# A change to a kernel

A Trainium2 kernel in Tile. Each change is traced through the code before it is run; then its result is given, and at the end why.

## The inputs

From the reference program:

~~~python
D_MODEL = 1024
BATCH = 1
SEQ = 1024
DEPTH = 1
N_MEM = 256
EPS = 1e-6
NEG_INF = -1e30
D_FF = 2816
N_HEADS_A = 8
D_QK = 64
D_V = 64
Q_LORA = 256
KV_LORA = 256
N_IDX = 4
D_IDX = 64
TOPK_MAX = 256
Q_BLOCK = 128
CONV_CH = 512
CONV_WIDTH = 31
N_HEADS_M = 4
D_HEAD_M = 128
N_BRANCH = 3
SPLITS = (Q_LORA, KV_LORA, D_IDX, N_IDX, 2 * CONV_CH, N_HEADS_M * D_HEAD_M, N_BRANCH * D_MODEL)
D_IN = sum(SPLITS)
kernel_name = "hybrid_dsa_conformer_memory_block"
_drawn_inputs = setup_inputs
def setup_inputs(seed: int = 0) -> dict:
    key = jax.random.key(seed)
    ks = iter(jax.random.split(key, 40))
    def dense(shape, fan_in):
        return jax.random.normal(next(ks), (DEPTH,) + shape, jnp.float32) * (fan_in ** -0.5)
    def gain(n):
        return 1.0 + 0.02 * jax.random.normal(next(ks), (DEPTH, n), jnp.float32)
    def bias(n):
        return 0.02 * jax.random.normal(next(ks), (DEPTH, n), jnp.float32)
    x = jax.random.normal(next(ks), (BATCH, SEQ, D_MODEL), jnp.float32)
    mem = jax.random.normal(next(ks), (BATCH, N_MEM, D_MODEL), jnp.float32)
    return {
        "x": x, "mem": mem,
        "ffn1_pre_g": gain(D_MODEL), "ffn1_post_g": gain(D_MODEL),
        "ffn1_w_gu": dense((D_MODEL, 2 * D_FF), D_MODEL), "ffn1_w_down": dense((D_FF, D_MODEL), D_FF),
        "mix_pre_g": gain(D_MODEL), "mix_post_g": gain(D_MODEL),
        "w_in": dense((D_MODEL, D_IN), D_MODEL),
        "q_norm_g": gain(Q_LORA), "kv_norm_g": gain(KV_LORA),
        "w_uq": dense((Q_LORA, N_HEADS_A * D_QK), Q_LORA),
        "w_uk": dense((KV_LORA, N_HEADS_A, D_QK), KV_LORA),
        "w_uv": dense((KV_LORA, N_HEADS_A, D_V), KV_LORA),
        "w_idx_q": dense((Q_LORA, N_IDX * D_IDX), Q_LORA),
        "idx_ln_g": gain(D_IDX), "idx_ln_b": bias(D_IDX),
        "w_dsa_o": dense((N_HEADS_A * D_V, D_MODEL), N_HEADS_A * D_V),
        "w_dw": dense((CONV_WIDTH, CONV_CH), CONV_WIDTH), "b_dw": bias(CONV_CH),
        "conv_ln_g": gain(CONV_CH), "conv_ln_b": bias(CONV_CH),
        "w_conv_out": dense((CONV_CH, D_MODEL), CONV_CH),
        "mem_norm_g": gain(D_MODEL),
        "w_mem_kv": dense((D_MODEL, 2 * N_HEADS_M * D_HEAD_M), D_MODEL),
        "w_mem_o": dense((N_HEADS_M * D_HEAD_M, D_MODEL), N_HEADS_M * D_HEAD_M),
        "w_out": dense((D_MODEL, D_MODEL), D_MODEL),
        "ffn2_pre_g": gain(D_MODEL), "ffn2_post_g": gain(D_MODEL),
        "ffn2_w_gu": dense((D_MODEL, 2 * D_FF), D_MODEL), "ffn2_w_down": dense((D_FF, D_MODEL), D_FF),
    }
def setup_inputs(seed=0):
    import zlib
    import numpy as np
    out = dict(_drawn_inputs(seed))
    spreads = {}
    factors = {'ffn1_pre_g': 2.982,
     'ffn1_post_g': 4.151,
     'mix_post_g': 11.235,
     'q_norm_g': 4.911,
     'kv_norm_g': 8.0,
     'idx_ln_g': 5.5,
     'idx_ln_b': 5.389,
     'conv_ln_g': 29.592,
     'conv_ln_b': 34.56,
     'mem_norm_g': 8.0,
     'ffn2_pre_g': 23.153,
     'ffn2_post_g': 33.824,
     'b_dw': 5.812}
    for name, (base, spread) in spreads.items():
        noise = np.random.default_rng([zlib.crc32(name.encode()), seed]).standard_normal(out[name].shape)
        drawn = base * np.exp(spread * noise) if base else spread * noise
        out[name] = __import__('jax').numpy.asarray(drawn.astype(out[name].dtype))
    for name, factor in factors.items():
        out[name] = (out[name] * factor).astype(out[name].dtype)
    return out
~~~

## The kernel

This version passes the check below. Parts that the changes do not touch are left out, as marked.

~~~python
from collections import deque
from contextlib import ExitStack
import concourse.bass as bass
import concourse.tile as tile
from concourse import mybir
from concourse.masks import make_identity
F32 = mybir.dt.float32
F32R = mybir.dt.float32r
BF16 = mybir.dt.bfloat16
F16 = mybir.dt.float16
I32 = mybir.dt.int32
AF = mybir.ActivationFunctionType
OP = mybir.AluOpType
AX = mybir.AxisListType
PSUM = bass.MemoryType.PSUM
P = 128
T = 1024
D = 1024
NT = T // P
KT = D // P
FF = 2816
NF = FF // P
NMEM = 256
EPS = 1e-6
NEG = -1e30
TOPK = 256
SLOTS = 50
C_U, C_QM, C_G = 580, 1604, 2116
H_A, DH = 8, 64
TAPS = 31
FIRST = TOPK // P
# ... lines 32 to 38 stand in the diff
class Kern:
    def __init__(self, ctx, tc, A, out):
        self.tc, self.nc, self.A, self.out = tc, tc.nc, A, out
        nc = self.nc
        self.const = ctx.enter_context(tc.tile_pool(name="const", bufs=1))
        self.small = ctx.enter_context(tc.tile_pool(name="small", bufs=4))
        self.R = ctx.enter_context(tc.tile_pool(name="blocks", bufs=1))
        ps = ctx.enter_context(tc.tile_pool(name="psum", bufs=1, space=PSUM))
        self.free_slots, self.owner, self.rings = deque(range(SLOTS)), {}, {}
# ... lines 48 to 53 stand in the diff
        self.x2 = dram("x2_spill", [T, D])
        self.sig = dram("gate_spill", [3, KT, P, T])
        self.qk = dram("qk_spill", [8, 2, P, T])
        self.vs = dram("v_spill", [NT, P, 1024])
        self.qm = dram("qm_spill", [4, P, T])
        self.mkv = dram("mkv_spill", [2, P, T])
        self.br = dram("branch_spill", [4, 2, P, T])
    def blk(self, name, shape, dt=F32):
        i = self.free_slots.popleft()
        t = self.R.tile(list(shape), dt, name=name, tag=f"s{i}")
        self.owner[id(t)] = (i, t)
        return t
    def free(self, *tiles, first=False):
        for t in tiles:
            if isinstance(t, (list, tuple)):
                self.free(*t, first=first)
            elif t is not None:
                (self.free_slots.appendleft if first else self.free_slots.append)(self.owner.pop(id(t))[0])
    def ring(self, **kw):
        for name, k in kw.items():
            self.rings[name] = deque(self.free_slots.popleft() for _ in range(k))
    def drop(self, *names, first=False):
        for n in names:
            (self.free_slots.extendleft if first else self.free_slots.extend)(self.rings.pop(n))
    def rt(self, ring, name, shape, dt=F32):
        q = self.rings[ring]
        i = q.popleft()
        q.append(i)
# ... lines 82 to 87 stand in the diff
        return j if len(shape) == 2 else j.rearrange("p (a b) -> p a b", a=shape[1])
    def banks(self, **kw):
        self.bk = {n: deque(v) for n, v in kw.items()}
    def bank(self, group):
        q = self.bk[group]
        i = q.popleft()
        q.append(i)
        return self.pt[:, i] if isinstance(i, int) else self.pt[:, i[0]:i[0] + len(i)]
    def split(self, hi, lo, raw):
        self.nc.scalar.activation(hi, raw, AF.Copy)
        self.nc.vector.tensor_sub(lo, raw, hi.bitcast(F32))
    def weight(self, name, src, shape, ring="w", raw="wr"):
        raw = self.rt(raw, name + "r", shape)
        self.nc.sync.dma_start(raw, src)
        if ring:
            hi, lo = self.rt(ring, name + "h", shape, F32R), self.rt(ring, name + "l", shape, F32R)
        else:
            hi, lo = self.blk(name + "h", shape, F32R), self.blk(name + "l", shape, F32R)
        self.split(hi, lo, raw)
        return hi, lo
    def mm3(self, out, a, b, start, stop):
        mm = self.nc.tensor.matmul
        self.first = mm(out, a[0], b[0], start=start, stop=False)
        mm(out, a[0], b[1], start=False, stop=False)
        return mm(out, a[1], b[0], start=False, stop=stop)
    def bcast(self, name, *vecs):
        t = self.blk(name, [P, 1024])
        o = 0
        for v in vecs:
            n = v.shape[0]
            self.nc.sync.dma_start(t[:, o:o + n], v[None, :].to_broadcast([P, n]))
            o += n
        return t
# ... lines 121 to 134 stand in the diff
        self.run(self.norm_then_T(*a))
    def norm_then_T(self, x, g, xh, xl, col, kk, tp_group):
        nc = self.nc
        r = self.rms(x, D)
        xn = self.rt("xt", "xn", [P, D])
        nc.vector.scalar_tensor_tensor(xn, x, r, g, op0=OP.mult, op1=OP.mult)
        self.filled = None
        yield
        for k in range(0, KT, 4):
            tp = self.bank(tp_group).rearrange("p (a b) -> p a b", a=4)
            for q in range(4):
                tr = nc.tensor.transpose(tp[:, q], xn[:, (k + q) * P:(k + q + 1) * P], self.ident)
                if k == q == 0:
                    self.behind(tr, self.filled)
            for q in range(0, 4, kk):
                b = (k + q) // kk
                self.split(xh[b][:, :, col:col + P], xl[b][:, :, col:col + P], tp[:, q:q + kk])
    def new_x(self):
        return [[self.blk("xh", [P, 2, 512], F32R) for _ in range(4)],
                [self.blk("xl", [P, 2, 512], F32R) for _ in range(4)]]
    def xs(self, X, c, k, lo=0, n=512):
        return tuple(X[c][s][k // 2][:, k % 2, lo:lo + n] for s in range(2))
    def post(self, t, y, gpost, c, resid, dest):
        nc = self.nc
        xo = self.rt("xt", "xres", [P, D])
        nc.sync.dma_start(xo, resid[t * P:(t + 1) * P])
        r = self.rms(y, D)
        t1 = y if len(y.shape) == 2 else self.rt("xt", "t1", [P, D])
# ... lines 163 to 221 stand in the diff
        for k in range(KT):
            w, q = W[k // per], k % per
            self.mm3(pc[:, :n], self.xs(X, c, k, s, P), (w[0][:, q], w[1][:, q]), k == 0, k == KT - 1)
        return pc
    def lat_out(self, n, t, tp):
        c, s = t // 4, (t % 4) * P
        if t % 4 == 0:
            self.S.setdefault(n, []).append((self.blk(n + "h", [P, 2, 512], F32R), self.blk(n + "l", [P, 2, 512], F32R)))
        hi, lo = self.S[n][c]
        tv = tp[:, :256].rearrange("p (a b) -> p a b", a=2)
        self.split(hi[:, :, s:s + P], lo[:, :, s:s + P], tv)
    def latents(self, X):
        nc, A, S = self.nc, self.A, self.S
        W = A["w_in"]
        w0 = [self.weight("w", W[k * P:(k + 4) * P, 0:256].rearrange("(k p) f -> p k f", p=P), [P, 4, 256], None, "wr2") for k in (0, 4)]
        gl = self.bcast("glat", A["q_norm_g"], A["kv_norm_g"])
        ln = self.const.tile([P, 2], F32, name="idxln")
        for s in range(2):
            nc.sync.dma_start(ln[s * 64:(s + 1) * 64, 0:1], A["idx_ln_g"][:, None])
            nc.sync.dma_start(ln[s * 64:(s + 1) * 64, 1:2], A["idx_ln_b"][:, None])
        S["widx"] = self.const.tile([P, NT, 4], F32, name="widx")
        self.ring(cn=2)
        for t in range(NT):
            pc = self.lat_in(X, t, w0, 4, 256)
            r = self.rms(pc[:, :256], 256, "lq")
            cn = self.rt("cn", "cn", [P, 512])
            nc.vector.scalar_tensor_tensor(cn[:, :256], pc[:, :256], r, gl[:, :256], op0=OP.mult, op1=OP.mult)
            tp = self.bank("tpc")
            for q in range(2):
                nc.tensor.transpose(tp[:, q * P:(q + 1) * P], cn[:, q * P:(q + 1) * P], self.ident)
            self.lat_out("cq", t, tp)
            yield 2.8
        self.free(w0)
        w1 = [self.weight("w", W[k * P:(k + n) * P, 256:580].rearrange("(k p) f -> p k f", p=P), [P, n, 324], None, "wr2")
              for k, n in ((0, 3), (3, 3), (6, 2))]
        S["ki"] = (self.blk("kih", [P, T], F32R), self.blk("kil", [P, T], F32R))
        for t in range(NT):
            pc = self.lat_in(X, t, w1, 3, 324)
            ki = pc[:, 256:320]
            st = self.sm("lst", 3)
            nc.scalar.activation(self.junk((P, 256)), pc[:, :256], AF.Square, accum_out=st[:, 0:1])
            nc.vector.tensor_scalar(self.junk((P, 64), "v"), ki, 1.0, None, op0=OP.mult, op1=OP.add, accum_out=st[:, 2:3])
            mu = self.sm("lmu", 2)
            nc.vector.tensor_scalar_mul(mu[:, 0:1], st[:, 2:3], -1.0 / 64)
            nc.vector.tensor_scalar_mul(mu[:, 1:2], st[:, 2:3], -2.0 / 64)
            nc.scalar.activation(self.junk((P, 64)), ki, AF.Square, bias=mu[:, 1:2], scale=2.0, accum_out=st[:, 1:2])
# ... lines 268 to 273 left out
            tp = self.bank("tpc")
# ... lines 275 to 277 left out
            ts = slice(t * P, (t + 1) * P)
# ... lines 279 to 290 left out
    def index_q(self):
        nc, A, S = self.nc, self.A, self.S
        w = self.weight("wiq", A["w_idx_q"].rearrange("(k p) f -> p k f", p=P), [P, 2, 256], None, "wr2")
        qi = S["qi"] = [self.blk("qi", [P, T], F32R) for _ in range(4)]
        for c in range(2):
            for m in range(2):
                pq = self.proj64(w, m, S["cq"], c, "one")
                cs = slice(c * 512, c * 512 + 512)
# ... lines 299 to 304 left out
    def scores(self):
        nc, S = self.nc, self.S
        qi = S["qi"]
        self.ring(rl=2)
        sc = S["sc"] = []
# ... lines 310 to 333 left out
    def topk(self):
        nc, S = self.nc, self.S
        V = nc.vector
        sc = S["sc"]
        ns = [(i + 1) * P for i in SEL]
# ... lines 339 to 343 left out
        col = {q: z for z, q in enumerate(order)}
# ... lines 345 to 350 left out
        cnt, kth, goal, sg, ge, gi = cst("cnt"), cst("kth"), cst("goal"), cst("sg"), cst("ge"), cst("gi", I32)
# ... lines 352 to 381 left out
        lo, hi, cy = cst("lo", I32), cst("hi", I32), cst("cy", I32)
        V.tensor_scalar(lo, ti, 0xFFFF, None, op0=OP.bitwise_and)
        V.tensor_scalar(lo, lo, 1, None, op0=OP.add)
        V.tensor_scalar(hi, ti, 16, None, op0=OP.logical_shift_right)
        V.tensor_scalar(cy, lo, 16, None, op0=OP.logical_shift_right)
        V.tensor_tensor(hi, hi, cy, op=OP.add)
        V.tensor_scalar(lo, lo, 0xFFFF, None, op0=OP.bitwise_and)
        V.scalar_tensor_tensor(ci, hi, 16, lo, op0=OP.logical_shift_left, op1=OP.bitwise_or)
# ... lines 390 to 400 left out
        self.ring(tk=2)
# ... lines 402 to 444 left out
    def run(self, gen):
        for _ in gen:
            pass
    def gate(self, X, b, f):
        self.run(self.stored(X, C_G + b * D + f * P, self.sig[b, f], AF.Sigmoid))
# ... lines 450 to 462 left out
    def conv_consts(self):
        nc, A = self.nc, self.A
        raw = self.blk("taps", [P, 512])
# ... lines 466 to 469 left out
        tp = self.pt[:, 7].rearrange("p (a b) -> p a b", a=4)
# ... lines 471 to 481 left out
        self.free(u, first=True)
        return a
    def conv_norm(self, acc):
        nc = self.nc
        yt = [self.blk("yt", [P, 2, 512]) for _ in range(4)]
        st = self.const.tile([P, 3, NT], F32, name="cnst")
        y = lambda t: yt[t // 2][:, t % 2]
        for t in range(NT):
            tp = self.bank("cn")
# ... lines 491 to 499 left out
        for c in range(2):
            for t in range(4 * c, 4 * c + 4):
                nc.vector.tensor_scalar(y(t), y(t), st[:, 1, t:t + 1], r[:, t:t + 1], op0=OP.add, op1=OP.mult)
            for m in range(4):
# ... lines 504 to 508 left out
                cs = slice(c * 512, c * 512 + 512)
# ... lines 510 to 512 left out
    def mem_kv(self):
        nc, A, S = self.nc, self.A, self.S
        xs = []
# ... lines 516 to 547 left out
    def mem_attn(self):
        nc, S = self.nc, self.S
        K = self.weight("mk", self.mkv[0].rearrange("p (a b) -> p a b", a=4), [P, 4, NMEM], None, "wr2")
        V = self.weight("mv", self.mkv[1].rearrange("p (a b) -> p a b", a=2), [P, 2, 512], None, "wr2")
        sc = 128 ** -0.5
        self.ring(mq=2, pm=2, pT=2, st2=1)
        self.filled = None
        def scores(h, c):
            raw = self.rt("wr2", "qmr", [P, 512])
# ... lines 557 to 560 left out
            sm = self.sm("msm", 4)
            mx = self.sm("mmx", 4)
            for t2 in range(2):
                ps = self.bank("ms").rearrange("p (a b) -> p a b", a=2)
                for e in range(2):
                    ts = slice((2 * t2 + e) * P, (2 * t2 + e + 1) * P)
# ... lines 567 to 577 left out
        def values(h, c, p):
# ... lines 579 to 581 left out
            for mt in range(2):
                tp = self.bank("mt")
                for t in range(4):
                    tr = nc.tensor.transpose(tp[:, t * P:(t + 1) * P], p[:, t, mt * P:(mt + 1) * P], self.ident)
# ... lines 586 to 612 left out
    def qkv(self):
        nc, A, S = self.nc, self.A, self.S
        w = self.weight("wuv", A["w_uv"].rearrange("(k p) h d -> p k (h d)", p=P), [P, 2, 512], None, "wr2")
        self.ring(st2=2)
        for t in range(NT):
            s = self.rt("st2", "vst", [P, H_A, 2, DH], F32R)
            c, ts = t // 4, slice((t % 4) * P, (t % 4 + 1) * P)
# ... lines 620 to 626 left out
        for z, (n, pat, src) in enumerate((("w_uq", "(k p) f -> p k f", "cq"), ("w_uk", "(k p) h d -> p k (h d)", "ckv"))):
# ... lines 628 to 640 left out
        V = []
# ... lines 642 to 649 left out
    def behind(self, ins, *before):
        for b in before:
            if b is not None:
                self.tc.add_manual_dep(ins.ins, b.ins.name, mybir.DependencyInfo(
                    mybir.DependencyClass.NoSync, mybir.DependencyReason.DATA), reason="order")
    def attn(self):
# ... lines 656 to 658 left out
        self.filled = None
        for c in range(2):
            if c:
                self.banks(s=[(0, 1)], tp=[2, 3, 4], po=[5], fl=[6, 7])
            for h in range(H_A):
# ... lines 664 to 666 left out
                K = self.rt("qk", "K", [P, (4 * c + 4) * P], F32R)
# ... lines 668 to 686 left out
    def weights_of(self, Q, K, i0):
        nc = self.nc
        sc = DH ** -0.5
        pair = []
        for i in (i0, i0 + 1):
# ... lines 692 to 694 left out
            ps = self.bank("s")
            ps = (ps[:, None] if len(ps.shape) == 2 else ps)[:, :ng, :n2]
# ... lines 697 to 705 left out
            sm = self.sm("asm", 1)
# ... lines 707 to 711 left out
    def weigh(self, h, g, i0, pair, V, ob, qk):
# ... lines 713 to 717 left out
        first = True
        def values():
            nonlocal first
            pT, n, k2 = todo.popleft()
            for d in range(2):
                kt = 2 * k2 + d
                w = min(256, n - 256 * d)
                for z in (1, 0):
                    mm = nc.tensor.matmul(po[:, g * 256 + 256 - w:g * 256 + 256], V[k2][:, d * 4 + h % 4], pT[:, z, 256 * d:256 * d + w],
                                          start=kt == 0 and z == 1, stop=kt == i0 + 1 and z == 0)
                    if first:
                        self.behind(mm, self.filled)
                        first = False
        nb = i0 // 2 + 1
        for k2 in range(nb):
            tp = self.bank("tp")
            tiles = [(kt, r) for kt in (2 * k2, 2 * k2 + 1) for r in range(2) if kt <= i0 + r]
            for q, (kt, r) in enumerate(tiles):
                tr = nc.tensor.transpose(tp[:, q * P:(q + 1) * P], pair[r][:, kt * P:(kt + 1) * P], self.ident)
# ... lines 737 to 755 left out
    def branch(self, get, w, b, halves=(0, 1), last=None, group="fl"):
        nc, part = self.nc, self.S["part"]
        lo, nh = halves[0] * 512, len(halves) * 512
        first = not part
        for f2 in range(KT // 2):
            wt = self.weight("wo", w[:, f2 * 256:(f2 + 1) * 256].rearrange("(k p) f -> p k f", p=P), [P, 4, 256])
            for q in range(2):
# ... lines 763 to 767 left out
                for c in halves:
                    py = self.bank(group)
                    cs = slice(c * 512 - lo, c * 512 - lo + 512)
                    pr = part[f][:, c * 512:c * 512 + 512]
                    for k in range(4):
                        self.filled = self.mm3(py, (wt[0][:, k, q * P:(q + 1) * P], wt[1][:, k, q * P:(q + 1) * P]), get(k, c), k == 0, k == 3)
                        if k == 1:
                            yield 1.3
                    nc.vector.tensor_mul(pr if first else s[:, cs], py, s[:, cs])
                    if last:
                        nc.gpsimd.tensor_add(s[:, cs], s[:, cs], pr)
                        mb = self.blk("mg", [P, 2, 512], F32R)
                        self.split(mb[:, 0], mb[:, 1], s[:, cs])
                        last[c].append(mb)
                    elif not first:
                        nc.gpsimd.tensor_add(pr, s[:, cs], pr)
                    if c != halves[-1]:
                        yield 1.3
                yield 1.3
    def warm_up(self):
        nc = self.nc
        w = self.blk("warm", [P, 2, 512], F16)
        a, b = w[:, 0], w[:, 1]
        nc.vector.memset(a, 0.5)
        nc.vector.memset(b, 0.25)
        for i in range(12):
            nc.tensor.matmul(self.pt[:, 6], (a, b)[i % 2][:, :P], b, start=True, stop=True)
        for i in range(12):
            nc.tensor.matmul(self.pt[:, 7, :256], (a, b)[i % 2][:, :P], b[:, :256], start=True, stop=True)
        self.free(w)
    def mix(self, lead, fill, ratio):
        done = want = 0.0
        for cost in lead:
            want += cost * ratio
            while done < want:
                n = next(fill, None)
                if n is None:
                    break
                done += n
    def build(self):
        nc, A, S = self.nc, self.A, self.S
        warm = self.const.tile([P, 1], F32, name="warm")
        nc.vector.memset(warm, 1.0)
        nc.scalar.activation(warm, warm, AF.Sqrt)
        self.ring(wr=3, xt=6, w=9)
# ... lines 813 to 849 stand in the diff
        for q in G["ahead"]:
            self.run(q)
        self.drop("w", "st")
        self.ring(w=4, st=2, acc=1, wr2=2)
        self.conv_consts()
        u, ends = [], []
        def early():
            yield from self.latents(X)
            self.index_q()
            yield 5.2
            yield from self.qkv()
            yield from self.scores()
        def heavy():
            for m in range(4):
                u.append(self.glu(X, m))
                yield 20.8
            for h in range(AHEAD, 4):
                self.run(self.mem_q(X, h))
                yield 10.4
            todo = [(b, f) for b in (0, 2, 1) for f in range(KT)]
            for b, f in todo[:-4]:
                self.gate(X, b, f)
                yield 10.4
            ends.extend(self.stored(X, C_G + b * D + f * P, self.sig[b, f], AF.Sigmoid) for b, f in todo[-4:])
            for e in ends[:2]:
                next(e)
            yield 0.0
        fill = heavy()
        self.banks(pc=[0, 1, 2], tpc=[3, 4], fl=[5, 6, 7], two=[(0, 1), (2, 3)], one=[3, 4])
        self.mix(early(), fill, FILL_E)
        self.banks(fl=[5, 6, 7], ms=[0, 1], mt=[2, 3], mo=[4])
        self.mix(self.mem_attn(), fill, FILL_M)
        self.drop("wr2")
        self.banks(fl=[4, 5, 6, 7])
        for _ in fill:
# ... lines 885 to 887 left out
        self.drop("acc", first=True)
        acc = [self.conv(m, u[m]) for m in range(4)]
        self.banks(cn=[0, 1, 2, 3], fl=[4, 5, 6, 7])
        cn = self.conv_norm(acc)
        self.ring(qk=4)
        next(cn)
        for e in ends[:-2]:
            self.run(e)
        for _ in range(2):
            for e in ends[-2:]:
                next(e)
        self.free(X[0])
        cb = next(cn)
        self.ring(p=4, pT=3)
        for e in ends[-2:]:
            self.run(e)
        self.drop("w", "st", "wr")
        self.free(X[1])
        self.ring(wr=2, w=4, st=2)
        self.banks(s=[0, 1], tp=[2, 3, 4], po=[5], fl=[6, 7])
        M = [[], []]
        O = S["O"] = []
        S["part"] = []
        y_a = lambda c, group: self.branch(lambda k, c: (O[4 * c + k][:, 0], O[4 * c + k][:, 1]), A["w_dsa_o"], 0, (c,), M, group)
        def outputs():
            half = lambda B: lambda k, c: tuple(x[:, c * 512:c * 512 + 512] for x in B[k])
            yield from self.branch(half(cb), A["w_conv_out"], 1)
            self.free(*cb)
            om = [tuple(self.blk("om", [P, T], F32R) for _ in range(2)) for _ in range(4)]
            for h in range(4):
                for r in range(2):
                    nc.sync.dma_start(om[h][r].bitcast(F32), self.br[h, r])
            yield from self.branch(half(om), A["w_mem_o"], 2)
            self.free(*om)
            yield from y_a(0, "fl")
            self.free(O[:4])
        fill = outputs()
        self.mix(self.attn(), fill, 1.0)
        for _ in fill:
            pass
        self.drop("qk", "p", "pT", "wr", "st", "w")
        self.ring(wr=3, w=6, st=3)
        self.free(S["packs"])
        self.banks(two=[(0, 1), (2, 3)], tp=[4, 5, 6, 7], one=[4, 5, 6, 7])
        for _ in y_a(1, "one"):
            pass
        self.free(O[4:], S["part"])
        self.drop("w", "st")
# ... lines 936 to 949 stand in the diff
                    mb = M[c][k]
                    cs = slice(n * 512, n * 512 + 512)
                    self.filled = self.mm3(py[:, n], (mb[:, 0, s], mb[:, 1, s]), (wo[k][0][:, cs], wo[k][1][:, cs]), k == 0, k == KT - 1)
# ... lines 953 to 969 stand in the diff
    "w_uk": (256, 8, 64), "w_uv": (256, 8, 64), "w_idx_q": (256, 256), "idx_ln_g": (64,), "idx_ln_b": (64,), "w_dsa_o": (512, D),
    "w_dw": (TAPS, 512), "b_dw": (512,), "conv_ln_g": (512,), "conv_ln_b": (512,), "w_conv_out": (512, D), "mem_norm_g": (D,),
    "w_mem_kv": (D, D), "w_mem_o": (512, D), "w_out": (D, D), "ffn2_pre_g": (D,), "ffn2_post_g": (D,), "ffn2_w_gu": (D, 2 * FF),
    "ffn2_w_down": (FF, D),
}
def emit(tc, A, out):
    with ExitStack() as ctx:
        Kern(ctx, tc, A, out).build()
def kernel(**inputs):
    import numpy as _np
    import concourse.bacc as _bacc
    from concourse.bass_utils import run_bass_kernel_spmd as _run
    nc = _bacc.Bacc("TRN2", target_bir_lowering=False, num_devices=1)
    arrays, A = {}, {}
    for name, shape in _SHAPES.items():
        a = _np.ascontiguousarray(_np.asarray(inputs[name]).reshape(shape))
        arrays[f"in_{name}"] = a
        A[name] = nc.dram_tensor(f"in_{name}", shape, F32, kind="ExternalInput").ap()
    out = nc.dram_tensor("out_0", (T, D), F32, kind="ExternalOutput").ap()
    with tile.TileContext(nc) as tc:
        emit(tc, A, out)
    r = _run(nc, [arrays], core_ids=[0])
    return r.results[0]["out_0"].reshape(1, T, D)
~~~

## The check

Each version is built for the chip and then run in the instruction-level simulator with its race detector on. The run must end, and the outputs must be finite and agree with the reference within bounds. A version can fail by a data race, a semaphore race, a deadlock, NaN or inf, wrong values, a read of memory that it has not written, or a refusal by the build. The simulator fills memory that was never written with NaN and refuses most reads of bytes that still belong to an earlier tile. Tile gives a tile its slot at its first write; tiles of one tag take their slots in the order in which the code first writes them, while other ready work may be reordered; a deadlock over slots is found when the kernel is built.

## Change 1, to the kernel above

~~~diff
--- before.py
+++ after.py
@@ -32,7 +32,7 @@
 FILL_E = 0.7
 FILL_M = 1.7
 FILL_A = (0.7, 0.7)
-LATE = 3
+NP = NF // 2
 AHEAD = 3
 ON_ACT = (1, 2, 3, 5)
 SEL = list(range(FIRST, NT))
@@ -48,6 +48,10 @@
         self.pt = ps.tile([P, 8, 512], F32, name="banks")
         self.ident = self.const.tile([P, P], F32, name="ident")
         make_identity(nc, self.ident)
+        self.ones = self.const.tile([P, P], BF16, name="ones")
+        nc.vector.memset(self.ones, 1.0)
+        self.scal = self.const.tile([P, 96], F32, name="scal")
+        self.zcol = self.ncol = 0
         self.S = {}
         dram = lambda name, shape, dt=F32: tc.dram_tile(shape, dt, name=name)
         self.x1 = dram("x1_spill", [T, D])
@@ -82,6 +86,12 @@
         return self.R.tile(list(shape), dt, name=name, tag=f"s{i}")
     def sm(self, name, n, dt=F32, bufs=4):
         return self.small.tile([P, n], dt, name=name, tag=name, bufs=bufs)
+    def one(self, n=1, dt=F32):
+        if self.ncol + n > 96:
+            self.ncol = 0
+        t = self.scal[:, self.ncol:self.ncol + n]
+        self.ncol += n
+        return t if dt == F32 else t.bitcast(dt)[:, :n]
     def junk(self, shape, e="a"):
         n = shape[-1] if len(shape) == 2 else shape[1] * shape[2]
         j = self.small.tile([P, 1024], BF16, name="junk" + e, tag="junk" + e, bufs=1)[:, :n]
@@ -121,14 +131,14 @@
     def rstd(self, ss, n, name):
         nc = self.nc
         w = ss.shape[1]
-        v = self.sm(name + "v", w)
+        v = self.sm(name + "v", w) if w > 1 else self.one()
         nc.vector.tensor_scalar(v, ss, 1.0 / n, EPS, op0=OP.mult, op1=OP.add)
         nc.scalar.activation(v, v, AF.Sqrt)
-        r = self.sm(name + "i", w)
+        r = self.sm(name + "i", w) if w > 1 else self.one()
         nc.vector.reciprocal(r, v)
         return r
     def rms(self, x, n, name="rn"):
-        ss = self.sm(name + "s", 1)
+        ss = self.one()
         self.nc.scalar.activation(self.junk(x.shape), x, AF.Square, accum_out=ss)
         return self.rstd(ss, n, name)
     def norm_T(self, *a):
@@ -163,59 +173,83 @@
         t1v = t1 if len(y.shape) == 2 else t1.rearrange("p (a b) -> p a b", a=2)
         gv = gpost if len(y.shape) == 2 else gpost.rearrange("p (a b) -> p a b", a=2)
         nc.vector.scalar_tensor_tensor(t1v, y, r, gv, op0=OP.mult, op1=OP.mult)
-        nc.vector.scalar_tensor_tensor(xo, t1, c, xo, op0=OP.mult, op1=OP.add)
+        if c:
+            nc.vector.scalar_tensor_tensor(xo, t1, c, xo, op0=OP.mult, op1=OP.add)
+        else:
+            nc.gpsimd.tensor_add(xo, t1, xo)
         nc.sync.dma_start(dest[t * P:(t + 1) * P], xo)
         return xo
-    def ffn(self, X, w_gu, w_dn, done, xt):
+    def pow2(self, bits, name, up, back):
+        V = self.nc.vector
+        q = self.one(dt=I32)
+        V.tensor_scalar(q, bits, 24, 23, op0=OP.logical_shift_right, op1=OP.logical_shift_left)
+        s, v = self.one(), self.one()
+        V.tensor_scalar(s.bitcast(I32), q, -1.0, float(up << 23), op0=OP.mult, op1=OP.add)
+        V.tensor_scalar(v.bitcast(I32), q, float(back << 23), None, op0=OP.add)
+        return s, v
+    def gain_scale(self, g, name):
+        V = self.nc.vector
+        m = self.one()
+        V.tensor_tensor_reduce(out=self.junk((P, D), "v"), in0=g, in1=g, scale=1.0, scalar=0.0, op0=OP.mult, op1=OP.max, accum_out=m)
+        s, v = self.pow2(m.bitcast(I32), name, 197, 57)
+        V.tensor_scalar_mul(g, g, s)
+        return v
+    def square(self, ss, x):
+        self.nc.scalar.activation(self.junk(x.shape), x, AF.Square, accum_out=ss)
+    def frob(self, ss, name):
+        b = self.one(dt=BF16)
+        self.nc.vector.tensor_add(b, ss[:, 0:1], ss[:, 1:2])
+        self.zcol = (self.zcol + 1) % 16
+        z = self.pt[:, 7, self.zcol:self.zcol + 1]
+        self.nc.tensor.matmul(z, self.ones, b, start=True, stop=True)
+        return self.pow2(z.bitcast(I32), name, 202, 52)
+    def split_s(self, hi, lo, raw, s):
+        self.nc.scalar.activation(hi, raw, AF.Copy, scale=s)
+        self.nc.vector.scalar_tensor_tensor(lo, raw, s, hi, op0=OP.mult, op1=OP.subtract)
+    def x_block(self, X, *names):
+        for n in names:
+            X[n] = (self.blk("xh", [P, 4, 512], F16), self.blk("xl", [P, 4, 512], F16))
+    def x_rows(self, X, names, rows, col, tp_group):
         nc = self.nc
-        self.banks(two=[(0, 1), (2, 3)], one=[4, 5, 6, 7])
-        self.ring(h=4, sg=2)
-        y = [self.blk("y", [P, D]) for _ in range(NT)]
-        late = []
-        def down(t, parts, j):
-            s = slice((t % 4) * P, (t % 4 + 1) * P)
-            for c in range(2):
-                cs = slice(c * 512, c * 512 + 512)
-                py = self.bank("one")
-                for z, (hT, wd) in enumerate(parts):
-                    h = hT[t // 4]
-                    self.mm3(py, (h[:, 0, s], h[:, 1, s]), (wd[0][:, cs], wd[1][:, cs]), z == 0, z == len(parts) - 1)
-                if j == 0:
-                    nc.vector.tensor_copy(y[t][:, cs], py)
-                else:
-                    nc.vector.tensor_add(y[t][:, cs], py, y[t][:, cs])
-        for j in range(NF):
-            if j == NF - LATE:
-                self.drop("h")
-            w = [self.weight("w", w_gu[:, o + j * P:o + (j + 1) * P].rearrange("(k p) f -> p k f", p=P), [P, KT, P])
-                 for o in (0, FF)]
-            hT = []
-            for c in range(2):
-                pg = self.bank("two")
-                for g in range(2):
-                    for k in range(KT):
-                        self.mm3(pg[:, g], (w[g][0][:, k], w[g][1][:, k]), self.xs(X, c, k), k == 0, k == KT - 1)
-                sg = self.rt("sg", "sg", [P, 2, 512])
-                nc.scalar.activation(sg[:, 0], pg[:, 0], AF.Silu)
-                nc.vector.tensor_mul(sg[:, 1], pg[:, 1], sg[:, 0])
-                h = self.rt("h", "h", [P, 2, 512], F32R) if j < NF - LATE else self.blk("h", [P, 2, 512], F32R)
-                self.split(h[:, 0], h[:, 1], sg[:, 1])
-                hT.append(h)
-            wd = self.weight("wd", w_dn[j * P:(j + 1) * P], [P, D], "w" if j < NF - LATE else None)
-            if j < NF - LATE:
-                for t in range(NT):
-                    down(t, [(hT, wd)], j)
-            else:
-                late.append((hT, wd))
-        self.free(X, first=True)
-        self.drop("sg", "w")
-        self.ring(xt=xt)
-        for t in range(NT):
-            down(t, late, j)
-            if t % 4 == 3:
-                self.free([p[0][t // 4] for p in late])
-            done(t, y[t])
-        self.free([p[1] for p in late])
+        first = True
+        for n, r in zip(names, rows):
+            tp = self.bank(tp_group).rearrange("p (a b) -> p a b", a=4)
+            for q in range(4):
+                tr = nc.tensor.transpose(tp[:, q], r[:, q * P:(q + 1) * P], self.ident)
+                if first:
+                    self.behind(tr, self.filled)
+                    first = False
+            hi, lo = (X[n][s][:, :, col:col + P] for s in range(2))
+            nc.scalar.activation(hi, tp, AF.Copy)
+            nc.vector.tensor_sub(lo, tp, hi)
+    def x_tile(self, X, kept, t, x, g, tp_group, e):
+        V = self.nc.vector
+        r = self.rms(x, D)
+        col = t % 4 * P
+        if t < 4:
+            xn = self.blk("xk", [P, D])
+            kept.append(xn)
+        else:
+            xn = self.rt("xt", "xn", [P, D])
+        V.scalar_tensor_tensor(xn, x, r, g, op0=OP.mult, op1=OP.mult)
+        self.filled = None
+        if t < 4:
+            if t == 0:
+                self.x_block(X, "00", "10")
+            yield
+            self.x_rows(X, ("00", "10"), (xn[:, :512], xn[:, 512:]), col, tp_group)
+            return
+        if t == 4:
+            self.x_block(X, "T2", "T3", "T1", "T4", "11")
+        a, (blo, bhi) = kept[t - 4], (xn[:, :512], xn[:, 512:])
+        u, v = self.rt("xt", "tu", [P, 2, 512]), self.rt("xt", "tv", [P, 2, 512])
+        e.tensor_sub(u[:, 0], blo, a[:, :512])
+        e.tensor_sub(u[:, 1], bhi, u[:, 0])
+        e.tensor_sub(v[:, 0], bhi, blo)
+        e.tensor_sub(v[:, 1], a[:, 512:], u[:, 1])
+        self.free(a)
+        yield
+        self.x_rows(X, ("T2", "T3", "T1", "T4", "11"), (u[:, 1], v[:, 0], u[:, 0], v[:, 1], bhi), col, tp_group)
     def lat_in(self, X, t, W, per, n):
         pc = self.bank("pc")
         c, s = t // 4, (t % 4) * P
@@ -813,37 +847,42 @@
         self.banks(tp=[4, 5, 6, 7], fl=[0, 1, 2, 3])
         self.warm_up()
         self.mem_kv()
-        X = [self.new_x(), self.new_x()]
-        g = None
+        self.drop("w")
+        X, kept, g = {}, [], None
         for t in range(NT):
             x = self.rt("xt", "x", [P, D])
             nc.sync.dma_start(x, A["x"][t * P:(t + 1) * P])
-            g = g or self.bcast("gpre", A["ffn1_pre_g"])
-            c = t // 4
-            self.norm_T(x, g, X[c][0], X[c][1], (t % 4) * P, 2, "tp")
+            if t == 0:
+                g = self.bcast("gpre", A["ffn1_pre_g"])
+                F = Ffn(self, X, self.gain_scale(g, "xg"), A["ffn1_w_gu"], A["ffn1_w_down"])
+            self.run(self.x_tile(X, kept, t, x, g, "tp", nc.gpsimd))
+            if t == 3:
+                F.begin(0)
+        F.begin(1)
         self.free(g)
-        self.drop("xt")
+        self.drop("xt", "wr")
         G = {}
         X2 = [None, None]
         def head(t, y):
             if t == 0:
                 G["post"] = self.bcast("gpost", A["ffn1_post_g"])
+                nc.vector.tensor_scalar_mul(G["post"], G["post"], 0.5)
                 G["pre"] = self.bcast("gpre", A["mix_pre_g"])
                 self.banks(one=[4, 5], tp=[0, 1, 2, 3], fl=[6, 7])
-                self.ring(w=2 * AHEAD, st=AHEAD)
+                self.ring(wr=3, w=2 * AHEAD, st=AHEAD)
                 G["ahead"] = [self.mem_q(X2, h) for h in range(AHEAD)]
                 for q in G["ahead"]:
                     next(q)
             c = t // 4
             if t % 4 == 0:
                 X2[c] = self.new_x()
-            x1 = self.post(t, y, G["post"], 0.5, A["x"], self.x1)
+            x1 = self.post(t, y, G["post"], None, A["x"], self.x1)
             self.free(y)
             self.norm_T(x1, G["pre"], X2[c][0], X2[c][1], (t % 4) * P, 2, "tp")
             if t == NT - 1:
                 for q in G["ahead"]:
                     next(q)
-        self.ffn(X, A["ffn1_w_gu"], A["ffn1_w_down"], head, 4)
+        F.run(head, 4)
         X = X2
         self.free(G["post"], G["pre"])
         self.drop("xt")
@@ -936,14 +975,15 @@
         wo = [self.weight("wout", A["w_out"][k * P:(k + 1) * P], [P, D], None) for k in range(KT)]
         gpost = self.bcast("gpost", A["mix_post_g"])
         g = self.bcast("gpre", A["ffn2_pre_g"])
-        self.ring(xt=4)
-        X = [self.new_x(), None]
+        F = Ffn(self, {}, self.gain_scale(g, "xg"), A["ffn2_w_gu"], A["ffn2_w_down"])
+        self.drop("wr")
+        self.ring(xt=5)
+        kept = []
         nt = None
         for t in range(NT):
             c, s = t // 4, slice((t % 4) * P, (t % 4 + 1) * P)
             if t == 4:
                 self.free(M[0])
-                X[1] = self.new_x()
             py = self.bank("two")
             for k in range(KT):
                 for n in range(2):
@@ -953,17 +993,228 @@
             if nt:
                 self.run(nt)
             x2 = self.post(t, py, gpost, 1.0, self.x1, self.x2)
-            nt = self.norm_then_T(x2, g, X[c][0], X[c][1], (t % 4) * P, 2, "tp")
+            nt = self.x_tile(F.X, kept, t, x2, g, "tp", nc.vector)
             next(nt)
+            if t == NT - 2:
+                F.begin(0)
+        self.free(M[1], wo)
+        F.begin(1)
         self.run(nt)
-        self.free(M[1], wo, g, gpost)
+        self.free(g, gpost)
         self.drop("xt")
-        self.ring(w=9)
         def tail(t, y):
             if t == 0:
                 G["post"] = self.bcast("gpost", A["ffn2_post_g"])
-            self.post(t, y, G["post"], 0.5, self.x2, self.out)
-        self.ffn(X, A["ffn2_w_gu"], A["ffn2_w_down"], tail, 6)
+                nc.vector.tensor_scalar_mul(G["post"], G["post"], 0.5)
+            self.post(t, y, G["post"], None, self.x2, self.out)
+        F.run(tail, 6)
+class Ffn:
+    def __init__(self, K, X, ivx, w_gu, w_dn):
+        self.K, self.nc, self.X, self.ivx, self.w_gu, self.w_dn = K, K.nc, X, ivx, w_gu, w_dn
+        self.raw, self.ss, self.sums, self.sc, self.w, self.ht, self.y = {}, {}, {}, {}, {}, {}, []
+        self.pb = deque(range(7))
+    def load(self, g, p):
+        K = self.K
+        r = self.raw[g, p] = [K.blk("w" + g, [P, 1024]) for _ in range(2)]
+        for q in range(2):
+            if g == "d":
+                src = self.w_dn[(2 * p + q) * P:(2 * p + q + 1) * P]
+                self.nc.sync.dma_start(r[q], src)
+            else:
+                o = (0 if g == "g" else FF) + 2 * p * P
+                src = self.w_gu[q * 512:(q + 1) * 512, o:o + 256].rearrange("(k p) f -> p k f", p=P)
+                self.nc.sync.dma_start(r[q].rearrange("p (k f) -> p k f", k=4), src)
+    def square(self, g, p):
+        K, V = self.K, self.nc.gpsimd
+        r = self.raw[g, p]
+        ss = self.ss[g, p] = K.one(2)
+        for q in range(2):
+            K.square(ss[:, q:q + 1], r[q])
+        if g != "d":
+            lo, hi = (x.rearrange("p (k f) -> p k f", k=4) for x in r)
+            a, b = (K.blk("ws", [P, 2, 4, P]) for _ in range(2))
+            self.sums[g, p] = (a, b)
+            V.tensor_add(a[:, 0], lo[:, :, P:], hi[:, :, P:])
+            V.tensor_sub(a[:, 1], a[:, 0], lo[:, :, :P])
+            V.tensor_sub(b[:, 0], lo[:, :, :P], lo[:, :, P:])
+            V.tensor_sub(b[:, 1], hi[:, :, :P], a[:, 1])
+    def scale(self, g, p):
+        K = self.K
+        s, v = K.frob(self.ss.pop((g, p)), "f" + g)
+        if g in "gu":
+            self.nc.vector.tensor_mul(v, v, self.ivx)
+        self.sc[g, p] = s, v
+    def split(self, g, p):
+        K = self.K
+        s = self.sc[g, p][0]
+        r = self.raw.pop((g, p))
+        if g == "d":
+            w = [K.blk("wds", [P, 2, 1024], F16) for _ in range(2)]
+            for q in range(2):
+                K.split_s(w[q][:, 0], w[q][:, 1], r[q], s)
+            K.free(r)
+            self.w[g, p] = w
+            return
+        lo, hi = (x.rearrange("p (k f) -> p k f", k=4) for x in r)
+        a, b = self.sums.pop((g, p))
+        t0 = K.blk("wt0", [P, 2, 4, P], F16)
+        t1 = K.blk("wt1", [P, 2, 4, 256], F16)
+        ta, tb = (K.blk("wts", [P, 2, 2, 4, P], F16) for _ in range(2))
+        K.split_s(t0[:, 0], t0[:, 1], lo[:, :, :P], s)
+        K.split_s(ta[:, 0], ta[:, 1], a, s)
+        K.split_s(t1[:, 0], t1[:, 1], hi, s)
+        K.split_s(tb[:, 0], tb[:, 1], b, s)
+        self.w[g, p] = {"00": t0, "01": t1[:, :, :, :P], "11": t1[:, :, :, P:], "S1": ta[:, :, 0], "S2": ta[:, :, 1],
+                        "S3": tb[:, :, 0], "S4": tb[:, :, 1], "all": (t0, t1, ta, tb)}
+        K.free(r, a, b)
+    PRODUCTS = {1: ("00", "00"), 6: ("S2", "T2"), 7: ("S3", "T3"), 5: ("S1", "T1"), 2: ("01", "10"), 4: ("11", "T4"), 3: ("S4", "11")}
+    def bank(self):
+        i = self.pb.popleft()
+        self.pb.append(i)
+        return self.K.pt[:, i]
+    def quad(self, g, p, sink):
+        K, V = self.K, self.nc.vector
+        tm = [K.blk("tm", [P, 2, 512]) for _ in range(2)]
+        p1, u2, u3, t4 = (tm[i][:, j] for i in range(2) for j in range(2))
+        w = self.w[g, p]
+        def do(*ns):
+            for n in ns:
+                wn, xn = self.PRODUCTS[n]
+                wv, xv = w[wn], self.X[xn]
+                b = self.bank()
+                for k in range(4):
+                    K.mm3(b, (wv[:, 0, k], wv[:, 1, k]), (xv[0][:, k], xv[1][:, k]), k == 0, k == 3)
+                if n == 1:
+                    self.nc.scalar.activation(p1, b, AF.Copy)
+                elif n == 6:
+                    V.tensor_add(u2, b, p1)
+                elif n == 7:
+                    V.tensor_add(u3, b, u2)
+                elif n == 5:
+                    V.tensor_add(u2, b, u2)
+                    sink(1, 1, b, u3, t4)
+                elif n == 2:
+                    sink(0, 0, b, p1, p1)
+                elif n == 4:
+                    sink(1, 0, b, u3, u3)
+                elif n == 3:
+                    sink(0, 1, b, u2, u2)
+                    K.free(tm, w["all"])
+                    del self.w[g, p]
+        return do
+    def gate(self, p):
+        K, nc = self.K, self.nc
+        sil = self.sil = [K.blk("sil", [P, 2, 512]) for _ in range(2)]
+        iv = self.sc.pop(("g", p))[1]
+        def sink(j, c, ps, add, tmp):
+            o = sil[j][:, c]
+            nc.vector.tensor_add(o, ps, add)
+            nc.scalar.activation(o, o, AF.Silu, scale=iv)
+        return self.quad("g", p, sink)
+    def up(self, p):
+        K, nc = self.K, self.nc
+        sil, left = self.sil, [2, 2]
+        iv = self.sc.pop(("u", p))[1]
+        ss = self.ss["h", p] = K.one(2)
+        def sink(j, c, ps, add, tmp):
+            o = sil[j][:, c]
+            nc.vector.tensor_add(tmp, ps, add)
+            nc.vector.scalar_tensor_tensor(o, tmp, iv, o, op0=OP.mult, op1=OP.mult)
+            left[j] -= 1
+            if not left[j]:
+                K.square(ss[:, j:j + 1], sil[j].rearrange("p a b -> p (a b)"))
+        self.raw["h", p] = sil
+        return self.quad("u", p, sink)
+    def split_h(self, p):
+        K = self.K
+        s = self.sc["h", p][0]
+        r = self.raw.pop(("h", p))
+        h = self.ht[p] = [K.blk("h", [P, 2, 1024], F16) for _ in range(2)]
+        for q in (1, 0):
+            K.split_s(h[q][:, 0], h[q][:, 1], r[q].rearrange("p a b -> p (a b)"), s)
+        K.free(r)
+    def down(self, p, ts):
+        K, V = self.K, self.nc.vector
+        if ts[0] == 0:
+            iv = K.one()
+            V.tensor_mul(iv, self.sc.pop(("h", p))[1], self.sc.pop(("d", p))[1])
+            self.iv = iv
+        iv, h, w = self.iv, self.ht[p], self.w["d", p]
+        for t in ts:
+            if p == 0:
+                self.y.append(K.blk("y", [P, D]))
+            s = slice(t * P, (t + 1) * P)
+            for c in range(2):
+                cs = slice(c * 512, c * 512 + 512)
+                py = self.bank()
+                for q in range(2):
+                    K.mm3(py, (h[q][:, 0, s], h[q][:, 1, s]), (w[q][:, 0, cs], w[q][:, 1, cs]), q == 0, q == 1)
+                if p == 0:
+                    V.tensor_scalar_mul(self.y[t][:, cs], py, iv)
+                else:
+                    V.scalar_tensor_tensor(self.y[t][:, cs], py, iv, self.y[t][:, cs], op0=OP.mult, op1=OP.add)
+        if ts[-1] == NT - 1:
+            K.free(h, w)
+            del self.ht[p], self.w["d", p]
+    def begin(self, part):
+        if part == 0:
+            self.load("g", 0)
+            self.load("u", 0)
+        elif part == 1:
+            for g in "gu":
+                self.square(g, 0)
+                self.scale(g, 0)
+                self.split(g, 0)
+    def run(self, done, xt):
+        K = self.K
+        self.load("d", 0)
+        self.load("g", 1)
+        for p in range(NP):
+            more = p + 1 < NP
+            G = self.gate(p)
+            if p == 0:
+                U = self.up(p)
+                for n in (1, 2):
+                    G(n)
+                    U(n)
+                G(6, 7, 5, 4, 3)
+            else:
+                G(1, 6, 7)
+                self.scale("h", p - 1)
+                self.split_h(p - 1)
+                G(5, 2, 4, 3)
+            if more:
+                self.square("g", p + 1)
+                self.load("u", p + 1)
+                self.scale("g", p + 1)
+                self.split("g", p + 1)
+                if p + 2 < NP:
+                    self.load("g", p + 2)
+            self.square("d", p)
+            if p and more:
+                self.down(p - 1, range(NT))
+            if p == 0:
+                U(6, 7, 5, 4, 3)
+            else:
+                U = self.up(p)
+                U(1, 6, 7, 5, 2, 4, 3)
+            if more:
+                self.square("u", p + 1)
+            self.scale("d", p)
+            self.split("d", p)
+            if more:
+                self.load("d", p + 1)
+                self.scale("u", p + 1)
+                self.split("u", p + 1)
+        K.free(*(self.X[n] for n in self.X), first=True)
+        self.down(p - 1, range(5))
+        self.scale("h", p)
+        self.split_h(p)
+        self.down(p - 1, range(5, NT))
+        K.ring(xt=xt)
+        for t in range(NT):
+            self.down(p, [t])
+            done(t, self.y[t])
 _SHAPES = {
     "x": (T, D), "mem": (NMEM, D), "ffn1_pre_g": (D,), "ffn1_post_g": (D,), "ffn1_w_gu": (D, 2 * FF), "ffn1_w_down": (FF, D),
     "mix_pre_g": (D,), "mix_post_g": (D,), "w_in": (D, 5188), "q_norm_g": (256,), "kv_norm_g": (256,), "w_uq": (256, 512),
~~~

### Trace

1. Hunks in order.
- Constants: `LATE` replaced by `NP = NF // 2` = 11.
- `__init__`: const tiles `ones` (256 B per partition), `scal` (96 fp32 columns, 384 B), counters `zcol`, `ncol`.
- `one()`: hands out columns of `scal`, restarting at 0 when `self.ncol + n > 96`.
- `rstd`/`rms`: width-1 statistics move from the `small` pool to `one()`.
- `post`: `c` may be None, then a GpSimd add.
- New helpers `pow2`, `gain_scale`, `frob` (bank 7, columns 0–15), `split_s`, `x_block`, `x_rows`, `x_tile`; old `ffn` removed.
- `build`: x tiles go into `X` dicts of fp16 pairs; `Ffn` objects; rings `wr`, `xt`, `w` dropped and remade.
- Class `Ffn`: loads, weight sums, seven products per quad, banks 0–6, scale columns from `one()`.

2. Space. The `scal` and `ones` tiles add 640 B, while several width-1 `small` tags with 4 bufs vanish. The change is small, and the total cannot be formed from the printed lines.

3. Does the slot deque run dry in FFN 1? Each split weight tile is 4096 B: `[P, 2, 4, 256]` F16 is 2048 × 2. At the start of trip p=2: X 14, y 8, split g 4, split u 4, sil 2, wds 2, raw d 2, raw g 2 = 38. `tm` and `sil` make 42; `split_h` takes 2 for a peak of 44 and frees 2; the gate end frees 6; the sums and `load("u", 3)` reach 40; `split` peaks at 44. Below 50.

4. FFN 2 is tighter. M 16, wo 16, gpost and g 2, xt 5, X "00" and "10" 4, kept 4 = 47. At t=4 `self.free(M[0])` leaves 39, and `x_block` of five names takes 10: 49; `self.free(a)` follows. By t=6 three kept blocks are gone, 46, and `F.begin(0)` takes 4: 50 exactly. `SLOTS = 50` holds it, provided the unseen lines hold no further slot.

5. Are the exponent tricks right? `q` is floor(E/2) << 23. For `frob`, s has exponent field 202 − floor(E/2) and v has 52 + floor(E/2); they sum to 254, so s·v = 1. The products with −1.0 and the multiples of 2^23 are exact in fp32. For a weight block of 256 × 1024 entries of variance 1/1024, the sum is about 256, E = 135, s = 2^8: entries fit fp16. The gain pair 197 and 57 also sums to 254.

6. Products. p1 = W00·X00; sums S1 = lo1+hi1 (a0), S2 = a0−lo0, S3 = lo0−lo1, S4 = hi0−a1, with T1..T4 made in `x_tile`. Outputs (0,0)=p1+p2, (1,1)=u3+p5, (1,0)=u3 + W11·T4, (0,1)=u2+p3. With T4 = a1−u1, where u1 = T2, the signs follow Winograd's form. Each bank's group opens with start at k=0 and closes at k=3, and TensorE order holds within it.

7. Bank 7. `frob` issues a one-column matmul with start=True. `Ffn.bank` uses 0–6 only, so no open group is cleared there. During `begin(1)` bank 7 also belongs to `tp`, whose transposes do not accumulate. The moving and stationary operands are both bf16, output fp32; VectorE alone reads `z`. Legal.

8. Now the lifetime of `one()` columns. A column is reused after 96 are handed out. Tile orders the overwrite after the earlier reads in program order, but a later read in program order sees the new contents. Which values live longer than one lap? `ss`, `s` and `v` of a pair live about one trip. `self.iv` lives within one `down` pair. `self.ivx`, however, is stored once in `Ffn.__init__` and is read by every `scale` of g and u: `self.nc.vector.tensor_mul(v, v, self.ivx)`.

9. How many columns are drawn? Per steady trip: `scale("h")` 4 (b, q, s, v); g `square` 2 + `scale` 4; d `square` 2; `iv` 1; h sums 2; u `square` 2; d `scale` 4; u `scale` 4: 25. Eleven pairs draw well over 200, so the counter must lap.

10. Positions, taking `mem_kv` to draw 6 (two norms; its lines are left out). `gain_scale`: m=6, q=7, s=8, v=9, so `ivx` is column 9. Eight `x_tile` calls draw 3 each: 34. `begin(1)` draws 12: 46. Trip p=0: h sums 48, g1 54, d0 square 56, u1 square 58, d0 scale 62, u1 scale 66. Trip p=1 adds 25: 91. Trip p=2: `scale("h", 1)` takes 91–94, `ncol` 95; `square("g", 3)` asks for 2, 97 > 96, so `ncol` becomes 0 and takes 0–1; g3 scale 2–5; `square("d", 2)` 6–7; `iv` 8; then `ss = self.ss["h", p] = K.one(2)` in `up(2)` takes 9 and 10.

11. Does anything restore column 9? `K.square(ss[:, j:j + 1], ...)` writes the per-partition sum of h² there. Later in the same trip `self.scale("u", 3)` multiplies `v` by `self.ivx`, which is now that sum instead of a small power of two. No line copies `ivx` out or draws it again. A different `mem_kv` count only moves the meeting point: a lap covers every column up to 94, and only the last one can be skipped on a pair request.

12. Is it finite? In FFN 1 the sum is roughly 1e4 and the true `ivx` near 2^-5, so up 3 is too large by about 1e5 to 1e6, and gates 4 to 6 likewise. h reaches about 1e12 to 1e13, its squared sum about 1e30, below the fp32 limit. `frob` bounds scaled h below 2^12, so fp16 does not overflow. On the next lap, g7's `v` lands at 9 itself and is squared in place, giving a tiny factor: still finite. `post` then normalises y, which is dominated by the corrupted pairs, so x1 is finite and wrong.

13. In FFN 2 the same lap occurs, with larger gains (23.153), so an overflow there is possible; the column position depends on omitted lines. The wrong factor in FFN 1 comes first in any case.

14. Other suspicions, briefly. `kept[t - 4]` is written at t<4 before its read. `tensor_tensor_reduce` with op1 max has an fp32 accumulator; whether the builder refuses it, the Trainium skill does not say.

15. Weighing: the overwritten `ivx` is certain on every schedule, since it follows from program order, and it raises no race or unwritten read, because the column belongs to one const tile that was written. Finite but wrong outputs are forecast, with overflow in FFN 2 a lesser possibility.

Verdict before the run: it gives wrong values (chance of passing: 4 in 100).

### Result

The version produced NaN or inf.

~~~text
NonfiniteError: dt.float32@sil_14776_set:[[1024, 128], [1, 1024]]_acted has 33368 nonfinite elements, 25.457763671875%
~~~

## Trying a fix

Steps 8 to 11 found it: `ivx` is overwritten, and repeated laps likely push `sil` to the 33368 nonfinite elements. It needs a column outside the ring. Separately, `U(2)` stores into `p1` before `U(6)` reads it in pair 0; the scratch `t4` mends that.

~~~diff
--- before.py
+++ after.py
@@ -88,5 +88,5 @@
         return self.small.tile([P, n], dt, name=name, tag=name, bufs=bufs)
     def one(self, n=1, dt=F32):
-        if self.ncol + n > 96:
+        if self.ncol + n > 95:
             self.ncol = 0
         t = self.scal[:, self.ncol:self.ncol + n]
@@ -194,5 +194,7 @@
         s, v = self.pow2(m.bitcast(I32), name, 197, 57)
         V.tensor_scalar_mul(g, g, s)
-        return v
+        keep = self.scal[:, 95:96]
+        V.tensor_copy(keep, v)
+        return keep
     def square(self, ss, x):
         self.nc.scalar.activation(self.junk(x.shape), x, AF.Square, accum_out=ss)
@@ -1095,5 +1097,5 @@
                     sink(1, 1, b, u3, t4)
                 elif n == 2:
-                    sink(0, 0, b, p1, p1)
+                    sink(0, 0, b, p1, t4)
                 elif n == 4:
                     sink(1, 0, b, u3, u3)
~~~

Column 95 is never handed out again, and the second network writes it only after the last read of the first. The ring loses one column; the printed values that stay longest, such as `self.iv` over 48 draws in `head`, still fit in 95. The scratch `t4` is already allocated, so no slot is added. The remaining risk is a race or an accuracy fault that the overflow hid, which weighs less than the two closed faults. Chance of passing: 80 in 100.

The patched version passed the check.

The run confirms that the two mends together pass, with no race or deadlock; neither was tested alone, and the patched version was not run on a chip. They cure the causes, giving up one ring column and adding one copy per gain. In the forecast, "over 48 draws in `head`" is too high: the last read of `self.iv`, at t = 7, follows seven `head` calls, hence 42 of the counted draws. Repeated laps are not needed for the overflow either: by the estimate below, one overwrite in FFN 2 is enough. How many columns the left-out lines draw is not shown, so the fit in 95 rests on the printed lines and on the passing run.

## Why change 1 failed

By the code, `one()` returns views of one tile, so Tile orders each overwrite but cannot preserve a value still wanted. Before the change no `ivx` existed, and `small` gave each statistic its own tile, whose slot waited for its last read. A chip would execute the same overwrite and be harmed. The second rule: scratch must not alias a partial sum that a later product still reads, in any call order that the code uses.

The trace in hindsight. Steps 8 to 11 found the real cause, and the recount of 25 draws and of columns 9 and 10 holds under the assumed six earlier draws. The forecast went wrong in steps 13 and 15. Step 13's "The wrong factor in FFN 1 comes first in any case" is true, but the forecast took the first wrong value for the first failure; wrong finite values are judged on outputs, while an overflow is reported on the way. Step 12's h of about 1e12 to 1e13 used FFN 1's gain of 2.982. With the printed `'ffn2_pre_g': 23.153`, a row's sum of h² is about 1e8; in place of an `ivx` near 2^-2 it enlarges gate and up by about 6e8 each. Then h reaches about 1e20, and its square passes fp32's limit. FFN 2 is thus the likely place, though the exact column and pair are not known.

Step 6 is incomplete. It checked the signs but not the temporaries: `up` writes its `tmp` with `nc.vector.tensor_add(tmp, ps, add)`, and product 2 passed `p1` there. With `for n in (1, 2)` before `U(6, 7, 5, 4, 3)`, product 6 adds to p1 + p2. Later trips run 6 before 2, and `gate` ignores `tmp`. Step 3's "Each split weight tile is 4096 B" is wrong for `t0`, which is `[P, 2, 4, P]` in F16 and so 2048 B; the slot counts do not depend on it. Step 12's bound of 2^12 on scaled h holds for an even exponent field; for an odd one it is about 2^12.5, which still fits fp16.

To carry over. When scalars move into a hand-made circular buffer, count draws between each value's write and last read, and carry a corrupted factor's size through every use with each block's own gains, squares included. For a scratch operand that aliases a live partial sum, check every call order that the code uses, the first trip's too.
